# A change to a kernel

A Trainium2 kernel in Tile. Each change is traced through the code before it is run; then its result is given, and at the end why.

## The inputs

From the reference program:

~~~python
D_MODEL = 1024
BATCH = 1
SEQ = 1024
DEPTH = 1
MEM_LEN = 256
HD = 64
SB_HEADS = 8
FOX_HEADS = 8
MEM_HEADS = 4
MEM_HD = 128
D_SB = SB_HEADS * HD
D_FOX = FOX_HEADS * HD
D_MEM = MEM_HEADS * MEM_HD
N_BRANCH = 3
D_FF = 4 * D_MODEL
BLOCK_Q = 128
EPS = 1e-6
NEG_INF = -1e30
SPLITS = (D_SB, D_SB, D_SB, D_FOX, D_FOX, D_FOX, FOX_HEADS, D_MEM, N_BRANCH * D_MODEL)
D_IN = sum(SPLITS)
kernel_name = "hybrid_stickbreak_fox_memory_block"
_drawn_inputs = setup_inputs
def setup_inputs(seed: int = 0) -> dict:
    key = jax.random.key(seed)
    ks = jax.random.split(key, 20)
    def w(k, shape, fan_in):
        return jax.random.normal(k, shape, jnp.float32) * fan_in ** -0.5
    def gain(k, shape):
        return 1.0 + 0.02 * jax.random.normal(k, shape, jnp.float32)
    L = DEPTH
    return {
        "x": jax.random.normal(ks[0], (BATCH, SEQ, D_MODEL), jnp.float32),
        "mem": jax.random.normal(ks[1], (BATCH, MEM_LEN, D_MODEL), jnp.float32),
        "g_mix_norm": gain(ks[2], (L, D_MODEL)),
        "g_mem_norm": gain(ks[3], (L, D_MODEL)),
        "w_in": w(ks[4], (L, D_MODEL, D_IN), D_MODEL),
        "b_forget": 3.0 + 0.5 * jax.random.normal(ks[5], (L, FOX_HEADS), jnp.float32),
        "g_fox_q": gain(ks[6], (L, HD)),
        "g_fox_k": gain(ks[7], (L, HD)),
        "g_mem_q": gain(ks[8], (L, MEM_HD)),
        "g_mem_k": gain(ks[9], (L, MEM_HD)),
        "w_mem_kv": w(ks[10], (L, D_MODEL, 2 * D_MEM), D_MODEL),
        "w_branch_sb": w(ks[11], (L, D_SB, D_MODEL), D_SB),
        "w_branch_fox": w(ks[12], (L, D_FOX, D_MODEL), D_FOX),
        "w_branch_mem": w(ks[13], (L, D_MEM, D_MODEL), D_MEM),
        "w_out": w(ks[14], (L, D_MODEL, D_MODEL), D_MODEL),
        "g_mlp_norm": gain(ks[15], (L, D_MODEL)),
        "w_ff_up": w(ks[16], (L, D_MODEL, D_FF), D_MODEL),
        "w_ff_down": w(ks[17], (L, D_FF, D_MODEL), D_FF),
    }
def setup_inputs(seed=0):
    import zlib
    import numpy as np
    out = dict(_drawn_inputs(seed))
    spreads = {}
    factors = {'g_mix_norm': 5.439,
     'g_mem_norm': 8.0,
     'g_fox_q': 8.0,
     'g_fox_k': 8.0,
     'g_mem_q': 8.0,
     'g_mem_k': 8.0,
     'g_mlp_norm': 9.261}
    for name, (base, spread) in spreads.items():
        noise = np.random.default_rng([zlib.crc32(name.encode()), seed]).standard_normal(out[name].shape)
        drawn = base * np.exp(spread * noise) if base else spread * noise
        out[name] = __import__('jax').numpy.asarray(drawn.astype(out[name].dtype))
    for name, factor in factors.items():
        out[name] = (out[name] * factor).astype(out[name].dtype)
    return out
~~~

## The kernel

This version passes the check below. Parts that the changes do not touch are left out, as marked.

~~~python
from contextlib import ExitStack
import numpy as np
import concourse.bacc as _bacc
import concourse.bass as bass
import concourse.tile as tile
from concourse import mybir
from concourse.bass_utils import run_bass_kernel_spmd as _run
from concourse.masks import make_identity
from concourse._compat import with_exitstack
F32 = mybir.dt.float32
F32R = mybir.dt.float32r
I32 = mybir.dt.int32
# ... lines 13 to 15 left out
P = 128
S = 1024
D = 1024
KD = D // P
ST = S // P
# ... lines 21 to 24 left out
NEG = -1e30
WS = 4 * 264
C_SBQ, C_SBK, C_SBV = 0, 512, 1024
C_FXQ, C_FXK, C_FXV = 1536, 2048, 2560
C_F, C_MQ, C_G = 3072, 3080, 3592
def f32(ap):
    return ap.bitcast(F32)
@with_exitstack
def tile_hybrid_block(
# ... lines 34 to 37 left out
    g_mix: bass.AP,
    g_memn: bass.AP,
    w_in: bass.AP,
    b_forget: bass.AP,
    g_fq: bass.AP,
    g_fk: bass.AP,
    g_mq: bass.AP,
    g_mk: bass.AP,
    w_kv: bass.AP,
    w_br: list,
    w_out: bass.AP,
    g_mlp: bass.AP,
    w_up: bass.AP,
    w_down: bass.AP,
    out: bass.AP,
):
    nc = tc.nc
    uid = [0]
    def nm(s):
        uid[0] += 1
        return f"{s}{uid[0]}"
# ... lines 59 to 65 stand in the diff
        def close(self):
            self.cm.__exit__(None, None, None)
    C = Pool("c", st=24, st16=8, ss=4)
    dram = ctx.enter_context(tc.tile_pool(name="dram", bufs=1, space=bass.MemoryType.DRAM))
    psum = ctx.enter_context(tc.tile_pool(name="ps", bufs=1, space=bass.MemoryType.PSUM))
    PSB = {"pp": 2, "sc": 3, "tr": 2, "pv": 1}
    def bank(tag):
        return psum.tile([P, 512], F32, tag=tag, name=nm(tag), bufs=PSB[tag])
    flip = [0]
    ROT = ("pp", "sc", "sc", "pp", "sc")
    def mmbank():
        flip[0] += 1
        return bank(ROT[flip[0] % 5])
    ident = C.p.tile([P, P], F32, tag="ident", name="ident")
    make_identity(nc, ident)
    tri = C.p.tile([P, P], F32, tag="tri", name="tri")
    nc.gpsimd.memset(tri, 0.0)
    nc.gpsimd.affine_select(out=tri, in_=tri, pattern=[[-1, P]], compare_op=ALU.is_ge,
                            fill=NEG, base=0, channel_multiplier=1)
    sm = C.p.tile([P, 8], F32, tag="sm", name="sm")
# ... lines 86 to 88 left out
    gq2, gk2, gmq, gmk, bfg = (sm[:, i:i + 1] for i in range(2, 7))
# ... lines 90 to 92 left out
    nc.sync.dma_start(gmq, g_mq)
    nc.sync.dma_start(gmk, g_mk)
    nc.sync.dma_start(bfg[:8], b_forget)
    nc.vector.tensor_scalar(gq2, gq2, HD ** -0.5, None, ALU.mult)
    nc.vector.tensor_scalar(gmq, gmq, P ** -0.5, None, ALU.mult)
    o_scr = [dram.tile([512, S], F32, name=f"o_scr{b}", tag=f"o_scr{b}") for b in range(3)]
    gate_scr = dram.tile([3 * D, S], F32, name="gate_scr", tag="gate_scr")
    fq_scr = dram.tile([8, 4, S], F32, name="fq_scr", tag="fq_scr")
    fk_scr = dram.tile([8, 4, S], F32, name="fk_scr", tag="fk_scr")
    def stat(n, dt=F32):
        return (C.t("st", [P, 2], dt) if n <= 2 else C.t("st16", [P, 16], dt))[:, :n]
    def rsqrt(ss, n, inv):
        v = stat(n)
        nc.vector.tensor_scalar(v, ss, inv, EPS, ALU.mult, ALU.add)
        y0 = stat(n, I32)
        nc.vector.tensor_scalar(y0, v.bitcast(I32), -0.5, 1597463007.0, ALU.mult, ALU.add)
        y = y0.bitcast(F32)
        for _ in range(3):
            a = stat(n)
            nc.vector.scalar_tensor_tensor(a, y, -0.5, y, ALU.mult, ALU.mult)
            nc.vector.tensor_tensor(a, a, v, ALU.mult)
            y2 = stat(n)
# ... lines 115 to 128 stand in the diff
    def mm3(ps, pairs):
        n = len(pairs)
        for i, ((lh, ll), (rh, rl)) in enumerate(pairs):
            nc.tensor.matmul(ps, lh, rh, start=(i == 0), stop=False)
            nc.tensor.matmul(ps, lh, rl, start=False, stop=False)
            nc.tensor.matmul(ps, ll, rh, start=False, stop=(i == n - 1))
    def normed_T(xt, gb, hi, lo, c0, scratch):
        ss = stat(1)
        xs = scratch()
        nc.scalar.activation(xs, xt, AF.Square, accum_out=ss)
        r = rsqrt(ss, 1, 1.0 / D)
        nc.vector.scalar_tensor_tensor(xs, xt, r, gb, ALU.mult, ALU.mult)
        for k4 in range(2):
            tr = bank("tr")
            for j in range(4):
                k = 4 * k4 + j
                nc.tensor.transpose(tr[:, j * P:(j + 1) * P], xs[:, k * P:(k + 1) * P], ident)
            tr4 = tr.rearrange("p (k s) -> p k s", s=P)
            h_ = hi[:, 4 * k4:4 * k4 + 4, c0:c0 + P]
            nc.scalar.activation(h_, tr4, AF.Copy)
            nc.vector.tensor_tensor(lo[:, 4 * k4:4 * k4 + 4, c0:c0 + P], tr4, f32(h_), ALU.subtract)
    def g_broadcast(pool, tag, g):
        gb = pool.t(tag, [P, D])
# ... lines 152 to 175 stand in the diff
    mvh = vt[:, 2048:3072].rearrange("p (j e) -> p j e", j=2)
    mvl = vt[:, 3072:4096].rearrange("p (j e) -> p j e", j=2)
    def head_stats(ps, ss, hd):
        sq = A.t("o", [P, 512])[:, :256]
        nc.scalar.activation(sq, ps, AF.Square)
        nc.vector.tensor_reduce(ss, sq.rearrange("p (h d) -> p h d", d=hd), AX.X, ALU.add)
    def natural(w2, hh, hl, s, n=256):
        ps = bank("pp")[:, :n]
        mm3(ps, [((hh[:, k, s * P:(s + 1) * P], hl[:, k, s * P:(s + 1) * P]),
                  (w2[k // 4][0][:, k % 4, :], w2[k // 4][1][:, k % 4, :])) for k in range(KD)])
        return ps
    def halves(w, cols):
        res = []
        for h in range(2):
            rows = slice(h * 512, (h + 1) * 512)
            pieces, off = [], 0
            for c0, n in cols:
                pieces.append((off, w[rows, c0:c0 + n]))
                off += n
            res.append(load_w(pieces, 4, off))
        return res
    for c in range(2):
        w2 = halves(w_kv, [(c * 256, 256)])
        raw = A.t("e", [P, D])[:, :512].rearrange("p (m d) -> p m d", m=2)
        ss = stat(4)
        for m in range(2):
            ps = natural(w2, mhh, mhl, m)
            nc.vector.tensor_copy(raw[:, m, :], ps)
            head_stats(ps, ss[:, 2 * m:2 * m + 2], P)
        r = rsqrt(ss, 4, 1.0 / P)
        raw4 = raw.rearrange("p m (h d) -> p (m h) d", h=2)
        nc.vector.tensor_tensor(raw4, raw4, r.unsqueeze(2).to_broadcast([P, 4, P]), ALU.mult)
        tr = bank("tr")
        for h in range(2):
            for m in range(2):
                nc.tensor.transpose(tr[:, (2 * h + m) * P:(2 * h + m + 1) * P],
                                    raw[:, m, h * P:(h + 1) * P], ident)
        dh = vt[:, 512 * c:512 * c + 512]
        dl = vt[:, 1024 + 512 * c:1024 + 512 * c + 512]
        nc.scalar.activation(dh, tr, AF.Copy, scale=gmk)
        nc.vector.scalar_tensor_tensor(dl, tr, gmk, f32(dh), ALU.mult, ALU.subtract)
    for c in range(2):
        w2 = halves(w_kv, [(512 + c * 256, 256)])
        for m in range(2):
            ps = natural(w2, mhh, mhl, m)
            dh = mvh[:, m, c * 256:(c + 1) * 256]
            nc.scalar.activation(dh, ps, AF.Copy)
            nc.vector.tensor_tensor(mvl[:, m, c * 256:(c + 1) * 256], ps, f32(dh), ALU.subtract)
    def mem_attention(h, half, qh, ql):
        pt_ = A.t("e", [P, D])
        pr = pt_.rearrange("p (t m) -> p t m", m=MEM)
        l = stat(4)
        for t2 in range(2):
            sc = bank("sc")
            for j in range(2):
                t = 2 * t2 + j
                mm3(sc[:, j * MEM:(j + 1) * MEM],
                    [((qh[:, t * P:(t + 1) * P], ql[:, t * P:(t + 1) * P]), (mkh[:, h, :], mkl[:, h, :]))])
            mx = stat(2)
            nc.vector.tensor_reduce(mx, sc.rearrange("p (t m) -> p t m", m=MEM), AX.X, ALU.max)
            nc.vector.tensor_scalar(mx, mx, -1.0, None, ALU.mult)
            for j in range(2):
                t = 2 * t2 + j
                nc.scalar.activation(pr[:, t, :], sc[:, j * MEM:(j + 1) * MEM], AF.Exp,
                                     bias=mx[:, j:j + 1], accum_out=l[:, t:t + 1])
        rl = stat(4)
        nc.vector.reciprocal(rl, l)
        for t in range(4):
            nc.vector.tensor_scalar(pr[:, t, :], pr[:, t, :], rl[:, t:t + 1], None, ALU.mult)
        pv = bank("pv")
        pairs = []
        for j in range(2):
            tr = bank("tr")
            for t in range(4):
                nc.tensor.transpose(tr[:, t * P:(t + 1) * P], pr[:, t, j * P:(j + 1) * P], ident)
            ph = A.t("pth", [P, 512], F32R)
            pl = A.t("ptl", [P, 512], F32R)
            nc.scalar.activation(ph, tr, AF.Copy)
            nc.vector.tensor_tensor(pl, tr, f32(ph), ALU.subtract)
            pairs.append(((mvh[:, j, h * P:(h + 1) * P], mvl[:, j, h * P:(h + 1) * P]), (ph, pl)))
        mm3(pv, pairs)
# ... lines 257 to 283 stand in the diff
                  (hh[:, k, half * 512:half * 512 + 512], hl[:, k, half * 512:half * 512 + 512]))
                 for k in range(KD)])
        return ps
    def values(c0, extra=None):
        vt = A.t("v", [P, 4096], F32R).rearrange("p (s h d) -> p s h d", s=ST, h=4)
        w2 = halves(w_in, [(c0, 256 + (8 if extra is not None else 0))])
        for s in range(ST):
            ps = natural(w2, hTh, hTl, s, 264 if extra is not None else 256)
            p4 = ps[:, :256].rearrange("p (h d) -> p h d", h=4)
            nc.scalar.activation(vt[:, s, :, 0:HD], p4, AF.Copy)
            nc.vector.tensor_tensor(vt[:, s, :, HD:P], p4, f32(vt[:, s, :, 0:HD]), ALU.subtract)
            if extra is not None:
                nc.vector.tensor_copy(extra[:, s * 8:(s + 1) * 8], ps[:, 256:264])
            yield vt
    def causal_pv(h4, vt, g, es, ob, oc):
        pv = bank("pv")[:, :256]
        js = list(range(2 * g + 1, -1, -1))
        for b in range(g + 1):
            tr = bank("tr")
            ph = A.t("pth", [P, 512], F32R)
            pl = A.t("ptl", [P, 512], F32R)
            lo_c = 0
            for jj in range(2):
                j = js[2 * b + jj]
                for a in range(2):
                    if j > 2 * g + a:
# ... lines 310 to 312 left out
                        continue
                    nc.tensor.transpose(tr[:, jj * 256 + a * P:jj * 256 + (a + 1) * P],
                                        es[a][:, j * P:(j + 1) * P], ident)
            nc.scalar.activation(ph[:, lo_c:], tr[:, lo_c:], AF.Copy)
            nc.vector.tensor_tensor(pl[:, lo_c:], tr[:, lo_c:], f32(ph[:, lo_c:]), ALU.subtract)
            for jj in range(2):
                j = js[2 * b + jj]
                for i, p in enumerate((ph, pl)):
# ... lines 321 to 324 left out
        nc.scalar.activation(o, pv[HD:P, :], AF.Copy)
        nc.vector.tensor_tensor(o, o, pv[0:HD, :], ALU.add)
    def chunks(i):
        res, n = [], P * (i + 1)
        for c in range(0, n, 512):
            m = min(512, n - c)
            res.append((c, max(m, 256), m))
        return res
    def sb_scores(h, g):
        es = []
        for a in range(2):
            i = 2 * g + a
            n = P * (i + 1)
            beta = A.t("e", [P, D])
            rho = A.t("r", [P, D])
            q = h["q"][i // 4][:, (i % 4) * P:(i % 4 + 1) * P]
            for ci, (c, m, u) in enumerate(chunks(i)):
                sc = bank("sc")[:, :m]
                nc.tensor.matmul(sc, q, h["k1"][ci][:, :m], start=True, stop=False)
                nc.tensor.matmul(sc, q, h["k2"][ci][:, :m], start=False, stop=True)
                nc.scalar.activation(beta[:, c:c + u], sc[:, :u], AF.Sigmoid, scale=HD ** -0.5)
                nc.scalar.activation(rho[:, c:c + u], sc[:, :u], AF.Sigmoid, scale=-HD ** -0.5)
            for t_, fill in ((rho, 1.0), (beta, 0.0)):
                nc.gpsimd.affine_select(out=t_[:, i * P:n], in_=t_[:, i * P:n], pattern=[[-1, P]],
                                        compare_op=ALU.is_gt, fill=fill, base=0, channel_multiplier=1)
            rev = rho[:, n - 1::-1] if n == D else rho[:, 0:n][:, ::-1]
            nc.vector.tensor_tensor_scan(out=rev, data0=rev, data1=zero.to_broadcast([P, n]),
                                         initial=1.0, op0=ALU.mult, op1=ALU.add)
            nc.vector.tensor_tensor(beta[:, 0:n - 1], beta[:, 0:n - 1], rho[:, 1:n], ALU.mult)
            es.append(beta)
        return es
    def fox_scores(h, g):
        es = []
        for a in range(2):
            i = 2 * g + a
            n = P * (i + 1)
            e = A.t("e", [P, D])
            q = h["q"][i // 4][:, (i % 4) * P:(i % 4 + 1) * P]
            q2 = h["q2"][i // 4][:68, (i % 4) * P:(i % 4 + 1) * P]
            ch = chunks(i)
            mx, l, scs = stat(2), stat(2), []
            for ci, (c, m, u) in enumerate(ch):
                sc = bank("sc")[:, :m]
                nc.tensor.matmul(sc, q, h["k1"][ci][:, :m], start=True, stop=False)
                nc.tensor.matmul(sc, q2, h["k2"][ci][:68, :m], start=False, stop=True)
                if c + u == n:
                    dg = sc[:, u - P:u]
                    nc.vector.tensor_tensor(dg, dg, tri, ALU.add)
                nc.vector.tensor_reduce(mx[:, ci:ci + 1], sc[:, :u], AX.X, ALU.max)
                scs.append(sc)
            nx = stat(1)
            if len(ch) == 2:
                nc.vector.tensor_tensor(nx, mx[:, 0:1], mx[:, 1:2], ALU.max)
                nc.vector.tensor_scalar(nx, nx, -1.0, None, ALU.mult)
            else:
                nc.vector.tensor_scalar(nx, mx[:, 0:1], -1.0, None, ALU.mult)
            for ci, (c, m, u) in enumerate(ch):
                nc.scalar.activation(e[:, c:c + u], scs[ci][:, :u], AF.Exp, bias=nx,
                                     accum_out=l[:, ci:ci + 1])
            lt = l[:, 0:1]
            if len(ch) == 2:
                lt = stat(1)
                nc.vector.tensor_tensor(lt, l[:, 0:1], l[:, 1:2], ALU.add)
            rl = stat(1)
            nc.vector.reciprocal(rl, lt)
            nc.vector.tensor_scalar(e[:, :n], e[:, :n], rl, None, ALU.mult)
            es.append(e)
        return es
    def new_heads(keys):
        return [{k: [None, None] for k in keys} for _ in range(2)]
    def sb_proj(p, heads):
        w = load_w([(0, w_in[:, C_SBQ + p * P:C_SBQ + (p + 1) * P])], 8, P)
# ... lines 397 to 403 stand in the diff
        yield
        w = load_w([(0, w_in[:, C_SBK + p * P:C_SBK + (p + 1) * P])], 8, P)
# ... lines 406 to 413 stand in the diff
                nc.vector.tensor_tensor(k2[:HD], src, f32(k1[:HD]), ALU.subtract)
                nc.vector.tensor_tensor(k2[HD:], src, f32(k1[:HD]), ALU.subtract)
        yield
    def fox_proj(p, heads):
        w2 = halves(w_in, [(C_FXQ + p * P, P), (C_FXK + p * P, P)])
        for half in range(2):
            raw = A.t("r", [P, D]).rearrange("p (t d) -> p t d", t=4)
            ss = C.t("ss", [P, 16])
            for t in range(4):
                ps = natural(w2, hTh, hTl, 4 * half + t)
                nc.scalar.activation(raw[:, t, :], ps, AF.Copy)
                head_stats(ps, ss[:, 4 * t:4 * t + 4], HD)
                if t < 3:
                    yield
            r = rsqrt(ss, 16, 1.0 / HD)
            raw16 = raw.rearrange("p t (h d) -> p (t h) d", h=4)
            nc.vector.tensor_tensor(raw16, raw16, r.unsqueeze(2).to_broadcast([P, 16, HD]), ALU.mult)
            trs = []
            for qk in range(2):
                tr = bank("tr")
                for t in range(4):
                    nc.tensor.transpose(tr[:, t * P:(t + 1) * P], raw[:, t, qk * P:(qk + 1) * P], ident)
                g_ = (gq2, gk2)[qk]
                for b in range(2):
                    hs = slice(b * HD, (b + 1) * HD)
# ... lines 439 to 467 stand in the diff
        y = A.t("r", [P, D])[:8]
        for half in range(2):
            ps = bank("pp")
            for t in range(4):
                s = 4 * half + t
                nc.tensor.transpose(ps[:8, t * P:(t + 1) * P], fn[:, s * 8:(s + 1) * 8], ident)
            nc.vector.tensor_scalar(y[:, half * 512:half * 512 + 512], ps[:8, :], bfg[:8], None, ALU.add)
        e = A.t("r", [P, D])[:8]
        nc.vector.scalar_tensor_tensor(e, y, -1.0, y, ALU.mult, ALU.min)
        nc.scalar.activation(e, e, AF.Exp)
        nc.scalar.activation(e, e, AF.Ln, bias=one[:8])
        nc.vector.scalar_tensor_tensor(y, y, 0.0, e, ALU.min, ALU.subtract)
        nc.vector.tensor_tensor_scan(out=y, data0=y, data1=zero[:8].to_broadcast([8, S]), initial=0.0,
                                     op0=ALU.add, op1=ALU.add)
        for half in range(2):
            cols = slice(half * 512, half * 512 + 512)
            yh = y[:, cols]
            for sgn, dst, r0, o0 in ((1.0, fq_scr, 0, 2), (-1.0, fk_scr, 2, 0)):
                fh = A.t("pth", [P, 512], F32R)[:8]
                fl = A.t("ptl", [P, 512], F32R)[:8]
                nc.scalar.activation(fh, yh, AF.Copy, scale=sgn)
                nc.vector.scalar_tensor_tensor(fl, yh, sgn, f32(fh), ALU.mult, ALU.subtract)
                nc.sync.dma_start(dst[:, r0, cols], f32(fh))
                nc.sync.dma_start(dst[:, r0 + 1, cols], f32(fl))
                on = A.t("pth", [P, 512], F32R)[:8]
                nc.gpsimd.memset(f32(on), 1.0)
                nc.sync.dma_start(dst[:, o0, cols], f32(on))
                nc.sync.dma_start(dst[:, o0 + 1, cols], f32(on))
    class Fill:
        def __init__(self):
            self.q = []
        def add(self, gen, n):
            self.q.append([gen, n])
        def left(self):
            return sum(n for _, n in self.q)
        def step(self, n):
            while n > 0 and self.q:
                try:
                    next(self.q[0][0])
                    self.q[0][1] -= 1
                    n -= 1
                except StopIteration:
                    self.q.pop(0)
        def drain(self):
            while self.q:
                self.step(1)
    def attend(scores, heads, vt, hbase, scr, fills):
        seq = [(b, g) for b in range(2) for g in range(4)]
        es = scores(heads[0], 0)
        ob = None
        for n, (b, g) in enumerate(seq):
            nxt = scores(heads[seq[n + 1][0]], seq[n + 1][1]) if n + 1 < len(seq) else None
            fills(n)
            if g % 2 == 0:
                ob = A.t("o", [P, 512])
            causal_pv((hbase + b) % 4, vt, g, es, ob, (g % 2) * 256)
            if g % 2 == 1:
                r0 = (hbase + b) * HD
                nc.sync.dma_start(scr[r0:r0 + HD, (g // 2) * 512:(g // 2) * 512 + 512], ob[:HD, :])
            es = nxt
    def run(gen):
        last = None
        for last in gen:
            pass
        return last
    holder = {}
    def values_to(key, c0, extra=None):
# ... lines 535 to 557 stand in the diff
                run(values_to("fx1", C_FXV + 256, fn))
                forget_rows(fn)
            if n >= 4:
                late.step((n % 2) if p < 3 else 2)
# ... lines 562 to 631 stand in the diff
        t = X.t("x", [P, D])
        nc.sync.dma_start(t, x[s * P:(s + 1) * P, :])
        xm.append(t)
    for c in range(4):
# ... lines 636 to 660 stand in the diff
        w = load_w([(0, w_up[:, f * P:(f + 1) * P])], 8, P)
        uh, ul = U.t("uh", [P, S], F32R), U.t("ul", [P, S], F32R)
# ... lines 663 to 670 stand in the diff
            nc.scalar.activation(uh[:, cols], r, AF.Copy)
            nc.vector.tensor_tensor(ul[:, cols], r, f32(uh[:, cols]), ALU.subtract)
# ... lines 673 to 679 stand in the diff
            ps = mmbank()
            mm3(ps, [((us[4 * fc + j][0][:, ts_], us[4 * fc + j][1][:, ts_]),
                      (w2[j // 2][0][:, j % 2, :], w2[j // 2][1][:, j % 2, :])) for j in range(4)])
            a_ = xm[s][:, cs]
            nc.vector.tensor_tensor(a_, a_, ps, ALU.add)
            if last:
                nc.sync.dma_start(out[s * P:(s + 1) * P, cs], a_)
    NC_ = NF // 4
    for f in range(4):
        up(f)
    for fc in range(NC_):
        more = fc + 1 < NC_
        if more:
            up(4 * fc + 4)
        down(fc, 0, not more)
        if more:
            up(4 * fc + 5)
        down(fc, 1, not more)
        if more:
# ... lines 699 to 708 stand in the diff
    arrays = {
        "x": x[0], "mem": mem[0], "g_mix": g_mix_norm, "g_memn": g_mem_norm, "w_in": w_in[0],
        "b_forget": b_forget.reshape(-1, 1), "g_fq": g_fox_q.reshape(-1, 1), "g_fk": g_fox_k.reshape(-1, 1),
        "g_mq": g_mem_q.reshape(-1, 1), "g_mk": g_mem_k.reshape(-1, 1), "w_kv": w_mem_kv[0],
        "w_b0": w_branch_sb[0], "w_b1": w_branch_fox[0], "w_b2": w_branch_mem[0], "w_out": w_out[0],
        "g_mlp": g_mlp_norm, "w_up": w_ff_up[0], "w_down": w_ff_down[0],
    }
    arrays = {k: np.ascontiguousarray(v) for k, v in arrays.items()}
    nc = _bacc.Bacc("TRN2", target_bir_lowering=False, num_devices=1)
    aps = {k: nc.dram_tensor(k, v.shape, F32, kind="ExternalInput").ap() for k, v in arrays.items()}
    out = nc.dram_tensor("out_0_dram", (S, D), F32, kind="ExternalOutput").ap()
    with tile.TileContext(nc) as tc:
        tile_hybrid_block(
            tc, aps["x"], aps["mem"], aps["g_mix"], aps["g_memn"], aps["w_in"], aps["b_forget"],
            aps["g_fq"], aps["g_fk"], aps["g_mq"], aps["g_mk"], aps["w_kv"],
            [aps["w_b0"], aps["w_b1"], aps["w_b2"]], aps["w_out"], aps["g_mlp"], aps["w_up"],
            aps["w_down"], out)
    r = _run(nc, [arrays], core_ids=[0])
    return np.asarray(r.results[0]["out_0_dram"]).reshape(1, S, D)
~~~

## The check

Each version is built for the chip and then run in the instruction-level simulator with its race detector on. The run must end, and the outputs must be finite and agree with the reference within bounds. A version can fail by a data race, a semaphore race, a deadlock, NaN or inf, wrong values, a read of memory that it has not written, or a refusal by the build. The simulator fills memory that was never written with NaN and refuses most reads of bytes that still belong to an earlier tile. Tile gives a tile its slot at its first write; tiles of one tag take their slots in the order in which the code first writes them, while other ready work may be reordered; a deadlock over slots is found when the kernel is built.

## Change 1, to the kernel above

~~~diff
--- before.py
+++ after.py
@@ -59,7 +59,8 @@
     class Pool:
         def __init__(self, name, side=None, **tags):
             self.tags = tags
-            self.cm = tc.tile_pool(name=name, bufs=1, **({"side": side} if side else {}))
+            self.cm = tc.tile_pool(name=name, bufs=1, reuse_waits="tile",
+                                   **({"side": side} if side else {}))
             self.p = self.cm.__enter__()
         def t(self, tag, shape, dt=F32):
             return self.p.tile(shape, dt, tag=tag, name=nm(tag), bufs=self.tags[tag])
@@ -115,14 +116,14 @@
             nc.vector.scalar_tensor_tensor(y2, a, 1.5, y, ALU.add, ALU.mult)
             y = y2
         return y
-    wp = [None]
-    def load_w(pieces, kk, n):
-        raw = wp[0].t("raw", [P, WS])[:, :kk * n].rearrange("p (k n) -> p k n", n=n)
+    def load_w(pieces, kk, n, pool=None):
+        pool = pool or W
+        raw = W.t("raw", [P, WS])[:, :kk * n].rearrange("p (k n) -> p k n", n=n)
         for off, src in pieces:
             m = src.shape[1]
             nc.sync.dma_start(raw[:, :, off:off + m], src.rearrange("(k p) n -> p k n", p=P))
-        hi = wp[0].t("whi", [P, WS], F32R)[:, :kk * n].rearrange("p (k n) -> p k n", n=n)
-        lo = wp[0].t("wlo", [P, WS], F32R)[:, :kk * n].rearrange("p (k n) -> p k n", n=n)
+        hi = pool.t("whi", [P, WS], F32R)[:, :kk * n].rearrange("p (k n) -> p k n", n=n)
+        lo = pool.t("wlo", [P, WS], F32R)[:, :kk * n].rearrange("p (k n) -> p k n", n=n)
         nc.scalar.activation(hi, raw, AF.Copy)
         nc.vector.tensor_tensor(lo, raw, f32(hi), ALU.subtract)
         return hi, lo
@@ -152,24 +153,26 @@
         nc.sync.dma_start(gb, g.partition_broadcast(P))
         return gb
     H = Pool("h", side="right", hi=1, lo=1)
-    W1 = Pool("w1", raw=2, whi=3, wlo=3)
-    wp[0] = W1
-    A = Pool("a", v=2, q=4, q2=4, k1=6, k2=6, pth=3, ptl=2, e=3, r=2, o=3)
+    W = Pool("w", raw=2, whi=3, wlo=3)
+    A = Pool("a", v=2, pth=3, ptl=2, e=3, r=2, o=3)
+    N = Pool("n0", gb=2, xt=3, xs=3)
     hTh = H.t("hi", [P, KD, S], F32R)
     hTl = H.t("lo", [P, KD, S], F32R)
     vt = A.t("v", [P, 4096], F32R)
     mhh = vt[:, :2048].rearrange("p (k s) -> p k s", k=KD)
     mhl = vt[:, 2048:].rearrange("p (k s) -> p k s", k=KD)
-    gb = g_broadcast(A, "r", g_memn)
+    gb = g_broadcast(N, "gb", g_memn)
     for m in range(2):
-        mt = A.t("e", [P, D])
+        mt = N.t("xt", [P, D])
         nc.sync.dma_start(mt, mem[m * P:(m + 1) * P, :])
-        normed_T(mt, gb, mhh, mhl, m * P, lambda: A.t("r", [P, D]))
-    gb = g_broadcast(A, "r", g_mix)
+        normed_T(mt, gb, mhh, mhl, m * P, lambda: N.t("xs", [P, D]))
+    gb = g_broadcast(N, "gb", g_mix)
     for s in range(ST):
-        xt = A.t("e", [P, D])
+        xt = N.t("xt", [P, D])
         nc.sync.dma_start(xt, x[s * P:(s + 1) * P, :])
-        normed_T(xt, gb, hTh, hTl, s * P, lambda: A.t("r", [P, D]))
+        normed_T(xt, gb, hTh, hTl, s * P, lambda: N.t("xs", [P, D]))
+    N.close()
+    B = Pool("b", q=4, q2=4, k1=6, k2=6)
     vt = A.t("v", [P, 4096], F32R)
     mkh = vt[:, 0:1024].rearrange("p (h m) -> p h m", h=4)
     mkl = vt[:, 1024:2048].rearrange("p (h m) -> p h m", h=4)
@@ -257,27 +260,29 @@
         ot = A.t("o", [P, 512])
         nc.scalar.activation(ot, pv, AF.Copy)
         nc.sync.dma_start(o_scr[2][h * P:(h + 1) * P, half * 512:(half + 1) * 512], ot)
-    for c in range(2):
-        w2 = halves(w_in, [(C_MQ + c * 256, 256)])
-        for half in range(2):
-            raw = A.t("r", [P, D]).rearrange("p (t d) -> p t d", t=4)
-            ss = stat(8)
-            for t in range(4):
-                ps = natural(w2, hTh, hTl, 4 * half + t)
-                nc.vector.tensor_copy(raw[:, t, :], ps)
-                head_stats(ps, ss[:, 2 * t:2 * t + 2], P)
-            r = rsqrt(ss, 8, 1.0 / P)
-            raw8 = raw.rearrange("p t (h d) -> p (t h) d", h=2)
-            nc.vector.tensor_tensor(raw8, raw8, r.unsqueeze(2).to_broadcast([P, 8, P]), ALU.mult)
-            for h in range(2):
-                tr = bank("tr")
+    def mem_queries():
+        for c in range(2):
+            w2 = halves(w_in, [(C_MQ + c * 256, 256)])
+            for half in range(2):
+                raw = A.t("r", [P, D]).rearrange("p (t d) -> p t d", t=4)
+                ss = stat(8)
                 for t in range(4):
-                    nc.tensor.transpose(tr[:, t * P:(t + 1) * P], raw[:, t, h * P:(h + 1) * P], ident)
-                qh = A.t("q", [P, 512], F32R)
-                ql = A.t("q2", [P, 512], F32R)
-                nc.scalar.activation(qh, tr, AF.Copy, scale=gmq)
-                nc.vector.scalar_tensor_tensor(ql, tr, gmq, f32(qh), ALU.mult, ALU.subtract)
-                mem_attention(2 * c + h, half, qh, ql)
+                    ps = natural(w2, hTh, hTl, 4 * half + t)
+                    nc.vector.tensor_copy(raw[:, t, :], ps)
+                    head_stats(ps, ss[:, 2 * t:2 * t + 2], P)
+                r = rsqrt(ss, 8, 1.0 / P)
+                raw8 = raw.rearrange("p t (h d) -> p (t h) d", h=2)
+                nc.vector.tensor_tensor(raw8, raw8, r.unsqueeze(2).to_broadcast([P, 8, P]), ALU.mult)
+                for h in range(2):
+                    tr = bank("tr")
+                    for t in range(4):
+                        nc.tensor.transpose(tr[:, t * P:(t + 1) * P], raw[:, t, h * P:(h + 1) * P], ident)
+                    qh = B.t("q", [P, 512], F32R)
+                    ql = B.t("q2", [P, 512], F32R)
+                    nc.scalar.activation(qh, tr, AF.Copy, scale=gmq)
+                    nc.vector.scalar_tensor_tensor(ql, tr, gmq, f32(qh), ALU.mult, ALU.subtract)
+                    mem_attention(2 * c + h, half, qh, ql)
+                    yield
     def transposed(w, hh, hl, half):
         ps = bank("pp")
         mm3(ps, [((w[0][:, k, :], w[1][:, k, :]),
@@ -397,7 +402,7 @@
         for half in range(2):
             ps = transposed(w, hTh, hTl, half)
             for b in range(2):
-                q = heads[b]["q"][half] = A.t("q", [P, 512], F32R)
+                q = heads[b]["q"][half] = B.t("q", [P, 512], F32R)
                 src = ps[b * HD:(b + 1) * HD, :]
                 nc.scalar.activation(q[:HD], src, AF.Copy)
                 nc.vector.tensor_tensor(q[HD:], src, f32(q[:HD]), ALU.subtract)
@@ -406,8 +411,8 @@
         for half in range(2):
             ps = transposed(w, hTh, hTl, half)
             for b in range(2):
-                k1 = heads[b]["k1"][half] = A.t("k1", [P, 512], F32R)
-                k2 = heads[b]["k2"][half] = A.t("k2", [P, 512], F32R)
+                k1 = heads[b]["k1"][half] = B.t("k1", [P, 512], F32R)
+                k2 = heads[b]["k2"][half] = B.t("k2", [P, 512], F32R)
                 src = ps[b * HD:(b + 1) * HD, :]
                 nc.scalar.activation(k1[:HD], src, AF.Copy)
                 nc.scalar.activation(k1[HD:], src, AF.Copy)
@@ -439,29 +444,29 @@
                     cols = slice(half * 512, half * 512 + 512)
                     src = tr[hs, :]
                     if qk == 0:
-                        q = heads[b]["q"][half] = A.t("q", [P, 512], F32R)
-                        q2 = heads[b]["q2"][half] = A.t("q2", [P, 512], F32R)
+                        q = heads[b]["q"][half] = B.t("q", [P, 512], F32R)
+                        q2 = heads[b]["q2"][half] = B.t("q2", [P, 512], F32R)
                         nc.sync.dma_start(f32(q2[HD:HD + 4, :]), fq_scr[2 * p + b, :, cols])
                         nc.scalar.activation(q[:HD], src, AF.Copy, scale=g_[hs])
                         nc.scalar.activation(q2[:HD], src, AF.Copy, scale=g_[hs])
                         nc.vector.scalar_tensor_tensor(q[HD:], src, g_[hs], f32(q[:HD]),
                                                        ALU.mult, ALU.subtract)
                     else:
-                        k1 = heads[b]["k1"][half] = A.t("k1", [P, 512], F32R)
-                        k2 = heads[b]["k2"][half] = A.t("k2", [P, 512], F32R)
+                        k1 = heads[b]["k1"][half] = B.t("k1", [P, 512], F32R)
+                        k2 = heads[b]["k2"][half] = B.t("k2", [P, 512], F32R)
                         nc.sync.dma_start(f32(k2[HD:HD + 4, :]), fk_scr[2 * p + b, :, cols])
                         nc.scalar.activation(k1[:HD], src, AF.Copy, scale=g_[hs])
                         nc.scalar.activation(k1[HD:], src, AF.Copy, scale=g_[hs])
                         nc.vector.scalar_tensor_tensor(k2[:HD], src, g_[hs], f32(k1[:HD]),
                                                        ALU.mult, ALU.subtract)
             yield
-    def gates():
-        for n in range(3 * KD):
+    def gates(b, func):
+        for n in range(b * KD, (b + 1) * KD):
             w = load_w([(0, w_in[:, C_G + n * P:C_G + (n + 1) * P])], 8, P)
             for half in range(2):
                 ps = transposed(w, hTh, hTl, half)
                 gt = A.t("o", [P, 512])
-                nc.scalar.activation(gt, ps, AF.Sigmoid)
+                nc.scalar.activation(gt, ps, func)
                 nc.sync.dma_start(gate_scr[n * P:(n + 1) * P, half * 512:(half + 1) * 512], gt)
             yield
     def forget_rows(fn):
@@ -535,23 +540,29 @@
         for vt in values(c0, extra):
             holder[key] = vt
             yield
-    gate_gen = gates()
     fox_order = (2, 3, 0, 1)
+    fn = C.p.tile([P, 64], F32, tag="fn", name="fn")
     heads = new_heads(("q", "k1", "k2"))
-    run(sb_proj(0, heads))
-    run(values_to("sb0", C_SBV))
-    fn = C.p.tile([P, 64], F32, tag="fn", name="fn")
+    fill = Fill()
+    fill.add(sb_proj(0, heads), 2)
+    fill.add(values_to("sb0", C_SBV), 8)
+    for n, _ in enumerate(mem_queries()):
+        if n >= 1:
+            fill.step(1 if n < 3 else 2)
+    fill.drain()
+    gate_fill = Fill()
+    gate_fill.add(gates(2, AF.Sigmoid), 8)
+    gate_fill.add(gates(0, AF.Sigmoid), 8)
     for p in range(4):
-        last = p == 3
         nh = new_heads(("q", "q2", "k1", "k2"))
         late = Fill()
-        if not last:
+        if p < 3:
             late.add(sb_proj(p + 1, nh), 2)
         else:
             late.add(fox_proj(fox_order[0], nh), 8)
         def fills(n, p=p, late=late):
-            if n % 4 != 3:
-                next(gate_gen, None)
+            if n % 2 == 0:
+                gate_fill.step(1)
             if p == 1 and n == 5:
                 run(values_to("sb1", C_SBV + 256))
             if p == 3 and n == 1:
@@ -562,70 +573,82 @@
         attend(sb_scores, heads, holder["sb0" if p < 2 else "sb1"], 2 * p, o_scr[0], fills)
         late.drain()
         heads = nh
-    for _ in gate_gen:
-        pass
+    gate_fill.drain()
+    order = ((2, 2), (0, 0), (1, 1))
+    def branch(bi, gpool, gtag, ttag):
+        b, sc_ = order[bi]
+        os_ = [None] * 4
+        ks = (2, 3, 0, 1)
+        for k in ks:
+            raw = W.t("raw", [P, WS])[:, :S]
+            nc.sync.dma_start(raw, o_scr[sc_][k * P:(k + 1) * P, :])
+            oh, ol = O.t("oh", [P, S], F32R), O.t("ol", [P, S], F32R)
+            nc.scalar.activation(oh, raw, AF.Copy)
+            nc.vector.tensor_tensor(ol, raw, f32(oh), ALU.subtract)
+            os_[k] = (oh, ol)
+        for d2 in range(4):
+            w = load_w([(0, w_br[b][:, d2 * 256:(d2 + 1) * 256])], 4, 256)
+            for dd in range(2):
+                d = 2 * d2 + dd
+                gt = gpool.t(gtag, [P, S])
+                nc.sync.dma_start(gt, gate_scr[b * D + d * P:b * D + (d + 1) * P, :])
+                if b == 1:
+                    nc.scalar.activation(gt, gt, AF.Sigmoid)
+                for half in range(2):
+                    cols = slice(half * 512, half * 512 + 512)
+                    ps = bank("pp") if bi < 2 else mmbank()
+                    mm3(ps, [((w[0][:, k, dd * P:(dd + 1) * P], w[1][:, k, dd * P:(dd + 1) * P]),
+                              (os_[k][0][:, cols], os_[k][1][:, cols])) for k in ks])
+                    a_ = acc[d][:, cols]
+                    if bi == 0:
+                        nc.vector.tensor_tensor(a_, ps, gt[:, cols], ALU.mult)
+                        continue
+                    tm = gpool.t(ttag, [P, 512])
+                    nc.vector.tensor_tensor(tm, ps, gt[:, cols], ALU.mult)
+                    nc.vector.tensor_tensor(a_, a_, tm, ALU.add)
+                    if bi == 2:
+                        nc.scalar.activation(mh[:, d, cols], a_, AF.Copy)
+                        nc.vector.tensor_tensor(ml[:, d, cols], a_, f32(mh[:, d, cols]), ALU.subtract)
+            yield
+    gate_fill.add(gates(1, AF.Copy), 8)
     for n_, p in enumerate(fox_order):
         nh = new_heads(("q", "q2", "k1", "k2"))
         late = Fill()
         if n_ < 3:
             late.add(fox_proj(fox_order[n_ + 1], nh), 8)
+        else:
+            gate_fill.drain()
+            H.close()
+            X = Pool("x", side="right", x=8)
+            O = Pool("o", side="right", oh=4, ol=4)
+            acc = [X.t("x", [P, S]) for _ in range(KD)]
+            late.add(branch(0, A, "r", "o"), 4)
+            late.add(branch(1, A, "r", "o"), 4)
         def fills(n, n_=n_, late=late):
             if n_ == 0 and n == 1:
                 run(values_to("fx0", C_FXV))
-            if n >= 4:
-                late.step(2)
+            if n_ < 3:
+                if n in (0, 2, 3):
+                    gate_fill.step(1)
+                if n >= 4:
+                    late.step(2)
+            else:
+                late.step(1)
         attend(fox_scores, heads, holder["fx0" if p < 2 else "fx1"], 2 * p, o_scr[1], fills)
         late.drain()
         heads = nh
+    B.close()
     A.close()
-    W1.close()
-    H.close()
-    W2 = Pool("w2", raw=3, whi=4, wlo=4)
-    wp[0] = W2
-    X = Pool("x", x=8)
-    M1 = Pool("m1", h=1, l=1)
-    M0 = Pool("m0", h=1, l=1)
-    G = Pool("g", gt=2, tmp=2)
-    O = Pool("o", side="right", oh=6, ol=6)
-    mh = [m.t("h", [P, KD, 512], F32R) for m in (M0, M1)]
-    ml = [m.t("l", [P, KD, 512], F32R) for m in (M0, M1)]
-    acc = [X.t("x", [P, S]) for _ in range(KD)]
-    order = ((2, 2), (0, 0), (1, 1))
-    for bi, (b, sc_) in enumerate(order):
-        os_ = []
-        for k in range(4):
-            raw = W2.t("raw", [P, WS])[:, :S]
-            nc.sync.dma_start(raw, o_scr[sc_][k * P:(k + 1) * P, :])
-            oh, ol = O.t("oh", [P, S], F32R), O.t("ol", [P, S], F32R)
-            nc.scalar.activation(oh, raw, AF.Copy)
-            nc.vector.tensor_tensor(ol, raw, f32(oh), ALU.subtract)
-            os_.append((oh, ol))
-        for d2 in range(4):
-            w = load_w([(0, w_br[b][:, d2 * 256:(d2 + 1) * 256])], 4, 256)
-            for dd in range(2):
-                d = 2 * d2 + dd
-                gt = G.t("gt", [P, S])
-                nc.sync.dma_start(gt, gate_scr[b * D + d * P:b * D + (d + 1) * P, :])
-                for half in range(2):
-                    cols = slice(half * 512, half * 512 + 512)
-                    ps = mmbank()
-                    mm3(ps, [((w[0][:, k, dd * P:(dd + 1) * P], w[1][:, k, dd * P:(dd + 1) * P]),
-                              (os_[k][0][:, cols], os_[k][1][:, cols])) for k in range(4)])
-                    a_ = acc[d][:, cols]
-                    if bi == 0:
-                        nc.vector.tensor_tensor(a_, ps, gt[:, cols], ALU.mult)
-                        continue
-                    tm = G.t("tmp", [P, 512])
-                    nc.vector.tensor_tensor(tm, ps, gt[:, cols], ALU.mult)
-                    nc.vector.tensor_tensor(a_, a_, tm, ALU.add)
-                    if bi == 2:
-                        nc.scalar.activation(mh[half][:, d, :], a_, AF.Copy)
-                        nc.vector.tensor_tensor(ml[half][:, d, :], a_, f32(mh[half][:, d, :]), ALU.subtract)
+    M = Pool("m", h=1, l=1)
+    G = Pool("g", gt=3, tmp=2)
+    mh = M.t("h", [P, KD, S], F32R)
+    ml = M.t("l", [P, KD, S], F32R)
+    run(branch(2, G, "gt", "tmp"))
     G.close()
     O.close()
-    H0 = Pool("h0", side="right", hi=1, lo=1)
+    H2 = Pool("h2", side="right", hi=1, lo=1)
     N = Pool("n", gb=1, xs=1)
-    h2 = [(H0.t("hi", [P, KD, 512], F32R), H0.t("lo", [P, KD, 512], F32R))]
+    h2h, h2l = H2.t("hi", [P, KD, S], F32R), H2.t("lo", [P, KD, S], F32R)
     gb = g_broadcast(N, "gb", g_mlp)
     xm = []
     for s in range(ST):
@@ -636,25 +659,16 @@
         w2 = halves(w_out, [(c * 256, 256)])
         for s in range(ST):
             ps = mmbank()[:, :256]
-            mhs, mls = mh[s // 4], ml[s // 4]
-            ts_ = slice((s % 4) * P, (s % 4 + 1) * P)
-            mm3(ps, [((mhs[:, k, ts_], mls[:, k, ts_]),
+            ts_ = slice(s * P, (s + 1) * P)
+            mm3(ps, [((mh[:, k, ts_], ml[:, k, ts_]),
                       (w2[k // 4][0][:, k % 4, :], w2[k // 4][1][:, k % 4, :])) for k in range(KD)])
             a_ = xm[s][:, c * 256:(c + 1) * 256]
             nc.vector.tensor_tensor(a_, a_, ps, ALU.add)
-            if c == 3 and s < 4:
-                normed_T(xm[s], gb, h2[0][0], h2[0][1], s * P, lambda: N.t("xs", [P, D]))
+            if c == 3:
+                normed_T(xm[s], gb, h2h, h2l, s * P, lambda: N.t("xs", [P, D]))
     N.close()
-    M0.close()
-    H1 = Pool("h1", side="right", hi=1, lo=1)
-    h2.append((H1.t("hi", [P, KD, 512], F32R), H1.t("lo", [P, KD, 512], F32R)))
-    N = Pool("n2", gb=1, xs=1)
-    gb = g_broadcast(N, "gb", g_mlp)
-    for s in range(4, ST):
-        normed_T(xm[s], gb, h2[1][0], h2[1][1], (s - 4) * P, lambda: N.t("xs", [P, D]))
-    N.close()
-    M1.close()
-    U = Pool("u", uh=6, ul=6, t=4)
+    M.close()
+    U = Pool("u", uh=6, ul=6, t=4, whi=2, wlo=2)
     NF = DFF // P
     us = [None] * NF
     def up(f):
@@ -663,8 +677,8 @@
         for half in range(2):
             cols = slice(half * 512, half * 512 + 512)
             ps = mmbank()
-            hh, hl = h2[half]
-            mm3(ps, [((w[0][:, k, :], w[1][:, k, :]), (hh[:, k, :], hl[:, k, :])) for k in range(KD)])
+            mm3(ps, [((w[0][:, k, :], w[1][:, k, :]), (h2h[:, k, cols], h2l[:, k, cols]))
+                     for k in range(KD)])
             r = U.t("t", [P, 512])
             nc.scalar.activation(r, ps, AF.Relu)
             nc.vector.tensor_tensor(r, r, r, ALU.mult)
@@ -673,7 +687,7 @@
         us[f] = (uh, ul)
     def down(fc, ch, last):
         cs = slice(ch * 512, ch * 512 + 512)
-        w2 = [load_w([(0, w_down[(4 * fc + 2 * j) * P:(4 * fc + 2 * j + 2) * P, cs])], 2, 512)
+        w2 = [load_w([(0, w_down[(4 * fc + 2 * j) * P:(4 * fc + 2 * j + 2) * P, cs])], 2, 512, U)
               for j in range(2)]
         for s in range(ST):
             ts_ = slice(s * P, (s + 1) * P)
@@ -699,10 +713,9 @@
             up(4 * fc + 6)
             up(4 * fc + 7)
     U.close()
+    H2.close()
     X.close()
-    W2.close()
-    H1.close()
-    H0.close()
+    W.close()
     C.close()
 def kernel(x, mem, g_mix_norm, g_mem_norm, w_in, b_forget, g_fox_q, g_fox_k, g_mem_q, g_mem_k,
            w_mem_kv, w_branch_sb, w_branch_fox, w_branch_mem, w_out, g_mlp_norm, w_ff_up, w_ff_down):
~~~

### Trace

1. The hunks, in order.
- `Pool` passes `reuse_waits="tile"` to `tile_pool`.
- `load_w` always takes "raw" from `W`; "whi"/"wlo" come from `W` or from a given pool.
- `W1` becomes `W` (raw=2, whi=3, wlo=3). `A` loses q, q2, k1 and k2. `N` ("n0": gb=2, xt=3, xs=3) serves the norms and closes, then `B` opens with q=4, q2=4, k1=6, k2=6.
- The memory-query loop becomes generator `mem_queries`, with a yield after each head.
- `sb_proj` and `fox_proj` take q, q2, k1 and k2 from `B`.
- `gates` takes a branch and a function.
- The driver interleaves `sb_proj(0)` and `values_to("sb0")` with `mem_queries`, and spreads the gates differently.
- `branch` becomes a generator; two branches run inside the last fox pass after `H.close()`, with X and O on the right side.
- `M` and `H2` are whole-width instead of halves; `U` gains whi=2 and wlo=2; the closes at the end change.

2. Space, bytes per partition. C: ident 512, tri 512, sm 32, fn 256, st 24*8=192, st16 8*64=512, ss 4*64=256, total 2272. H is 65536. W is 8*4224=33792. A is v 32768 + pth 6144 + ptl 4096 + e 12288 + r 8192 + o 6144 = 69632. B is 20*2048=40960. The sum is 212192 against about 208 KiB. The old A held 69632+40960=110592, so this peak is unchanged. With `N` (32768) in place of B it is 204000. In the last fox pass X 32768 + O 32768 replaces H exactly.

3. Later peaks. The `w_out` phase: 2272 + 33792 + M 65536 + N 8192 + X 32768 + H2 65536 = 208096. The MLP phase: U is 12*4096 + 4*2048 + 4*4224 = 74240, so 2272+33792+74240+32768+65536 = 208608. Both fit.

4. Pool nesting. Left: C, W, A, N; N closes and B opens; B and A close, M and G open; G closes, N opens and closes, M closes, U opens and closes, W, C. Right: H; then X, O; O closes, H2; H2, X. Each side is last in, first out. The old code also closed M0 (left) after opening H0 (right), so the sides are independent.

5. The new interleaving. `for n, _ in enumerate(mem_queries())` gets eight yields: c=0 gives n=0..3, c=1 gives n=4..7. `if n >= 1: fill.step(1 if n < 3 else 2)`. The queue holds `sb_proj(0, heads)` first, then the values. Code order is therefore:
- n=0: memory head (half 0, h=0).
- n=1: memory head (half 0, h=1), then the first part of `sb_proj`, up to its first yield.
- n=2: memory head (half 1, h=0), then the k part of `sb_proj`.
- n=3: memory head (half 1, h=1), then `sb_proj` ends with StopIteration, is popped, and values s=0 and s=1 are emitted.
- c=1 then starts with its own `halves`.

6. Do the "q" slots last? `B` has q=4. Memory heads n=0 and n=1 each write `qh = B.t("q", ...)`: tiles 1 and 2, last read by `mem_attention`, so released afterwards. The first part of `sb_proj` at n=1 loops over half 0..1 and b 0..1: `q = heads[b]["q"][half] = B.t("q", [P, 512], F32R)`. Those are tiles 3, 4, 5 and 6. Tiles 3 and 4 take the free slots; 5 and 6 take those of tiles 1 and 2 once released. All four slots now hold stick-breaking queries.

7. Who reads tiles 3..6, and when do they free? The last reader is `q = h["q"][i // 4][...]` in `sb_scores`, called from `attend(sb_scores, heads, ...)`, which comes after `fill.drain()` and so after all of `mem_queries`. The next memory head (n=2) needs tile 7: `nc.scalar.activation(qh, tr, AF.Copy, scale=gmq)` is its first write. It cannot get a slot until some `sb_scores` matmuls finish.

8. Could the scheduler pull `sb_scores` ahead to free a slot? Those matmuls write `bank("sc")` tiles. The memory head of n=2 writes its own "sc" tiles first in code order, through `mm3(sc[:, j * MEM:(j + 1) * MEM], [((qh[...], ql[...]), ...)])`, which reads tile 7. Tiles of one tag are first written in code order, so no `sb_scores` bank can be written before that `sc`. The cycle closes: `qh` tile 7 waits for release of tile 3, 4, 5 or 6; release waits for `sb_scores`; its "sc" bank waits for the first write of the memory head's "sc"; that write waits for `qh`. Three sc banks do not help, since the blocked one comes earlier in the order. "q2" is not the tight tag, since `sb_proj` does not use it; k1 and k2 take 4 of 6 slots.

9. Was this cycle absent before? The old code finished all memory heads before `run(sb_proj(0, heads))`, so only the sb queries remained live. In the pair loop, the projection for p+1 is stepped during `attend`. Its q tiles need heads[0]'s queries released, and those scores are already emitted by then. The constant 4 fits that use and not step 6's.

10. A second place: whi=3. `values` holds `w2 = halves(...)`, two whi and two wlo tiles, across all eight yields. At n=3 it emits s=0 and s=1 and still needs both for s=2..7. Then c=1 runs `w2 = halves(w_in, [(C_MQ + c * 256, 256)])`, two more tiles. One free slot remains, so the second tile waits for the values' tiles. The values' s=2 needs a "pp" bank (two slots) that comes in the order after the four `natural` banks of c=1, half 0. The first of those needs the missing weight tile at k=4. This is a second, independent cycle: four tiles live with three slots. The old code ran values with `run(...)` outright, so it did not arise.

11. The "v" tag: sb0 takes the slot of the first `vt`, whose last reads (`mhh`, `mhl`) precede it, while the second `vt` keeps mk/mv. sb1 takes that one at p=1, n=5, after the memory heads. That closes.

12. The gates: blocks 2 and 0 store sigmoid outputs; block 1 stores `AF.Copy` and `branch` applies `if b == 1: ... AF.Sigmoid`. The writes drain through `gate_fill.drain()` before the branches read. All `hTh` readers (projections, values, gates) are emitted before `H.close()`. That closes.

13. `branch(0)` and `branch(1)` read o_scr[2] and o_scr[0], both complete in code order before the last fox pass. In `branch`, `mh`/`ml` are used only when bi == 2, after `M` exists. What `reuse_waits="tile"` does is not shown, but it adds no slot to any tag.

14. Weighing. The "q" cycle of steps 6 to 8 is met first and holds on every schedule, because it rests only on slot counts and same-tag order. The whi/wlo cycle stands behind it. Space and pool nesting are sound. The build is expected to find a deadlock over slots while scheduling the memory head of n=2.

Verdict before the run: it deadlocks (chance of passing: 3 in 100).

### Result

The version deadlocked.

~~~text
DeadlockException: Deadlock detected!
Tile q283_1335 (needed by I-1337, InstActivation from kernel.py::282) is waiting for a slot of tag 'q' of pool 'b' (bufs=4); all of that tag's slots are held by q259_1155, q260_1158, q262_1186, q263_1189.
Tile whi344_1623 (needed by I-1625, InstActivation from kernel.py::127) is waiting for a slot of tag 'whi' of pool 'w' (bufs=3); all of that tag's slots are held by whi333_1551, whi336_1557, whi341_1617.
Tile raw507_2576 (needed by I-2577, InstDMACopy from kernel.py::124) is waiting for a slot of tag 'raw' of pool 'w' (bufs=2); all of that tag's slots are held by raw343_1621, raw472_2393.
Tile pp352_1687 (needed by I-1688, InstMatmult from kernel.py::133) is waiting for a slot of tag 'pp' of pool 'ps' (bufs=2); all of that tag's slots are held by pp348_1629, pp350_1658.
If the tiles on a line above must be live at the same time, raise bufs= for their tag or give some of them another tag.
  line 733, in kernel: with tile.TileContext(nc) as tc:
~~~

## Trying a fix

Steps 6 to 8 found the q cycle: q283_1335 is memory head n=2's qh, and q259_1155 to q263_1189 are the four stick-breaking queries. Step 10 found the weight cycle: whi344_1623 is c=1's second tile, facing whi333_1551, whi336_1557 (values) and whi341_1617 (its own first).

~~~diff
--- before.py
+++ after.py
@@ -278,5 +278,5 @@
                     for t in range(4):
                         nc.tensor.transpose(tr[:, t * P:(t + 1) * P], raw[:, t, h * P:(h + 1) * P], ident)
-                    qh = B.t("q", [P, 512], F32R)
+                    qh = B.t("q2", [P, 512], F32R)
                     ql = B.t("q2", [P, 512], F32R)
                     nc.scalar.activation(qh, tr, AF.Copy, scale=gmq)
@@ -548,6 +548,6 @@
     fill.add(values_to("sb0", C_SBV), 8)
     for n, _ in enumerate(mem_queries()):
-        if n >= 1:
-            fill.step(1 if n < 3 else 2)
+        if n in (1, 2, 6, 7):
+            fill.step(1 if n < 3 else 4)
     fill.drain()
     gate_fill = Fill()
~~~

Memory heads now use only q2, whose four slots hold two heads' pairs, leaving q to sb_proj. Values start at n=6, after every natural call of c=1, so their two weight pairs wait only on earlier readers. At n=1 the projection makes three live pairs, within whi=3. No bytes are added. The remaining risk is a fault hidden later, in the fox passes or under reuse_waits; their printed slot counts close, so passing is likely. Chance of passing: 84 in 100.

The patched version passed the check.

The run confirms that both circles are gone and that no later slot fault was hidden; the patched version was not run on a chip. The patch cures the fault and keeps the generators interleaved. It gives up filler work at n=3, 4 and 5, and lets only two memory heads hold query pairs at once. The two hunks were tested together, so neither is proven alone.

## Why change 1 failed

Two rules decide the case: tiles of one tag are first written in code order, and a slot comes free only when its holder's last access, write or read, is done. A tile held for a reader that stands behind the waiting tile, in another tag's order, closes a circle when no other slot of the waiting tile's tag can come free.

Before the change, program order protected both tags. All memory heads came before `run(sb_proj(0, heads))`, so no stick-breaking query was live while a memory head needed a "q" slot. The values ran outright, so their two weight pairs were never held across another `halves` call.

On a chip. The build stops while the instructions are being ordered, so no program exists and nothing reaches a chip.

The trace in hindsight. The verdict before the run was right. Steps 6 to 8 decided it, and the message shows that holder set.

Step 2: "st 24*8=192, ... total 2272" omits the padding of each tile to 32 bytes per partition. st takes 24*32=768, C 2848 and the peak 212768, still under the limit of about 212,800. The sum with `N` becomes 204576, and step 3's sums become 208672 and 209184.

Step 9: "Its q tiles need heads[0]'s queries released" names only half of the need, though heads[0]'s scores are indeed emitted by then. The q part is stepped at n=5 and writes four tiles, but heads[0] holds only two, so heads[1]'s queries must be released as well. The scores for (1, 3), which read heads[1]'s second half, are emitted at n=6. Those scores need no "pp" bank, so they can go ahead.

Step 10's weight circle shows in the message at whi344. The patched version keeps the pool layout of steps 2 to 4, so space and nesting hold.

To carry over. When generators are interleaved in a Tile kernel, count per tag the tiles held across each yield. Where they leave too few slots for the tiles that come next, check that their last readers do not stand, directly or through another tag's order, behind the tile that waits.
